# A change to a kernel

A Trainium2 kernel in raw Bass. Each change is traced through the code before it is run; then its result is given, and at the end why.

## The inputs

From the reference program:

~~~python
D_MODEL = 1024
BATCH = 1
SEQ = 1024
DEPTH = 2
DEC_BATCH = 8
DEC_SEQ = 4
PAST_LEN = 8192
PAGE_SIZE = 128
MIX_W = D_MODEL
N_MIXERS = 4
BRANCH_W = MIX_W // N_MIXERS
S5_CH = 16
S5_GROUPS = BRANCH_W // S5_CH
S5_STATE = 64
HGRN_HEADS = 4
HGRN_DK = 64
HGRN_DV = BRANCH_W // HGRN_HEADS
MLSTM_HEADS = 4
MLSTM_DH = BRANCH_W // MLSTM_HEADS
RET_HEADS = 4
RET_DK = 32
RET_DV = BRANCH_W // RET_HEADS
ROPE_BASE = 10000.0
CHUNK = 64
EPS = 1e-6
LOGI_PAD = -1e30
PROJ_SIZES = (
    BRANCH_W, BRANCH_W,
    HGRN_HEADS * HGRN_DK, HGRN_HEADS * HGRN_DK, BRANCH_W, BRANCH_W,
    BRANCH_W, BRANCH_W, BRANCH_W, BRANCH_W, MLSTM_HEADS, MLSTM_HEADS, BRANCH_W,
    RET_HEADS * RET_DK, RET_HEADS * RET_DK, BRANCH_W, BRANCH_W,
)
D_IN = sum(PROJ_SIZES)
kernel_name = 'hymba_style_s5_hgrn2_mlstm_retnet_step'
~~~

The reference program's inputs, by name, type and shape:

~~~text
x_prompt: float32 [1, 1024, 1024]
x_sample: float32 [8, 4, 1024]
state_s5_re: float32 [2, 8, 16, 64]
state_s5_im: float32 [2, 8, 16, 64]
state_hgrn: float32 [2, 8, 4, 64, 64]
state_mlstm_C: float32 [2, 8, 4, 64, 64]
state_mlstm_n: float32 [2, 8, 4, 64]
state_mlstm_m: float32 [2, 8, 4]
state_ret: float32 [2, 8, 4, 32, 64]
norm_w: float32 [2, 1024]
w_in: float32 [2, 1024, 3592]
w_out: float32 [2, 1024, 1024]
final_norm_w: float32 [1024]
s5_lambda_re: float32 [2, 16, 64]
s5_lambda_im: float32 [2, 16, 64]
s5_B_re: float32 [2, 16, 64, 16]
s5_B_im: float32 [2, 16, 64, 16]
s5_C_re: float32 [2, 16, 16, 64]
s5_C_im: float32 [2, 16, 16, 64]
s5_D: float32 [2, 256]
s5_log_dt: float32 [2, 16]
s5_w_glu: float32 [2, 256, 256]
hgrn_lb_logits: float32 [2, 256]
mlstm_b_i: float32 [2, 4]
mlstm_b_f: float32 [2, 4]
~~~

## The kernel

This version passes the check below. Parts that the changes do not touch are left out, as marked.

~~~python
from contextlib import ExitStack
import numpy as np
import concourse.bass as bass
from concourse import mybir
F32 = mybir.dt.float32
F32R = mybir.dt.float32r
U8 = mybir.dt.uint8
ALU = mybir.AluOpType
ACT = mybir.ActivationFunctionType
AX = mybir.AxisListType.X
P = 128
D = 1024
KT = D // P
SEQ, DEPTH, NB, DSEQ = 1024, 2, 8, 4
PAST = 8192
HALF = SEQ // 2
TS = NB * DSEQ
W = HALF + TS
WP = HALF + P
CH = 128
NCH = HALF // CH
WC = 264
D_IN = 3592
EPS = 1e-6
BLOCKS = [
# ... lines 26 to 33 left out
BLOCK = {b[0]: b for b in BLOCKS}
class Signal:
    def __init__(self, nc, ctx, name, keys, unit=1):
        self.sem = ctx.enter_context(nc.semaphore(name))
        self.name, self.unit, self.fired, self.keys = name, unit, set(), list(keys)
        self.value = {k: unit * (i + 1) for i, k in enumerate(self.keys)}
    def inc(self, key):
        assert key in self.value and key not in self.fired, (self.name, key)
        self.fired.add(key)
        return self.sem, self.unit
    def at(self, key):
        return self.sem, self.value[key]
class Chain:
    def __init__(self, nc, ctx, name):
        self.sem, self.n = ctx.enter_context(nc.semaphore(name)), 0
    def inc(self):
        self.n += 1
        return self.sem, 1
    def now(self):
        return self.sem, self.n
class Bank:
    def __init__(self, nc, ctx, name, uses, tensor):
        self.t = tensor
        self.full = Signal(nc, ctx, name + "_full", uses)
        self.free = Signal(nc, ctx, name + "_free", uses)
    def claim(self, pe, key):
        i = self.full.keys.index(key)
        if i:
            pe.wait_ge(*self.free.at(self.full.keys[i - 1]))
def pieces_of_block(n, name):
    odd = n % 2
    kinds = ([(j, m) for j in range(2) for m in range(1 + odd)] if BLOCK[name][3] == "ch"
             else [(t,) for t in range(NCH + odd)])
    return [(n, name) + k for k in kinds]
def weave(a, b):
    def groups(steps):
        out = []
        for x in steps:
            if out and (x[1] in ("A0", "A1", "P", "N", "u", "store") or x[1] is None or isinstance(x[1], tuple) and x[1][0] == "take"):
                out[-1].append(x)
            else:
                out.append([x])
        return out
# ... lines 77 to 88 left out
    def project(n, br, after=None):
        out, late = [], []
        for b in BLOCKS:
            if b[0][:2] == br and br in parts:
                ks = pieces_of_block(n, b[0])
                for k in ks:
                    out += [(("proj", n, b[0]), ("mm", k))] + late
                    late = [(("proj", n, b[0]), ("take", k))]
                late += (after or {}).get(b[0], [])
        return out + late
# ... lines 99 to 121 left out
    def norm(n):
        return [(("norm", n), t) for t in range(NCH + n % 2)]
    def outs(n):
        return [(("out", n), (n, b, t)) for b in range(4) for t in range(NCH + n % 2)]
    def s5set(l):
        return [(("s5set", l), x) for x in ("c", "v", "w", "s")] if "s5" in parts else []
    def s5(n, stages):
        return [(("s5", n), x) for x in stages] if "s5" in parts else []
# ... lines 130 to 150 left out
LEVELS = [64, 32, 16, 8, 4, 2, 1]
NL = len(LEVELS)
SLEV = [2, 1]
DLEV = [16, 8, 4, 2, 1]
DB = 32
CONST = {}
# ... lines 157 to 177 left out
    at, cols = 0, []
    for k, a in parts.items():
        a = np.asarray(a, np.float32)
        full = np.zeros((P, a.shape[1]), np.float32)
# ... lines 182 to 203 left out
def trunk_kernel(nc, inp, out, parts=("hg", "ml", "rt", "s5")):
    plan = make_plan(parts)
    ctx = ExitStack()
    with ctx:
        def sb(name, shape, dt=F32):
            return ctx.enter_context(nc.sbuf_tensor(name, shape, dt))
        def signal(name, keys, unit=1):
            return Signal(nc, ctx, name, keys, unit)
        def tiles_of(n):
            return range(NCH + n % 2)
        def chunk_len(c):
            return CH if c < NCH else TS
        def cols(c):
            return slice(c * CH, c * CH + chunk_len(c))
        def outs_of(n):
            return [(n, b, t) for b in range(4) for t in tiles_of(n)]
# ... lines 220 to 228 left out
        for s, part in plan:
# ... lines 230 to 246 left out
        def decayed_q(c):
            return ex.rearrange("p (a x) -> p a x", a=2) if c < NCH else hq2[:, :, 2 * HALF:2 * W]
        def mix_rows(br, n):
            if br == "hg" and n % 2:
                return [8, 9]
            return {"s5": [0, 1], "hg": [2, 3], "ml": [4, 5], "rt": [6, 7]}[br]
        def mix_order(n):
            return [k for br in ("s5", "hg", "ml", "rt") for k in mix_rows(br, n)]
        score_keys, upd_keys, aux_keys = [], [], []
        for s, part in plan:
# ... lines 257 to 285 left out
        psum = ctx.enter_context(nc.psum_tensor("psum", [P, 8, 512], F32))
        PB = [Bank(nc, ctx, f"proj{i}", [k for k in proj_uses if bank_of[k] == i], psum[:, i, :]) for i in range(3)]
        scores = Bank(nc, ctx, "scores", score_keys, psum[:, 3:5, :])
        outb = Bank(nc, ctx, "outb", mixes, psum[:, 5, :])
        aux = Bank(nc, ctx, "aux", aux_keys, psum[:, 6, :])
        upd = Bank(nc, ctx, "upd", upd_keys, psum[:, 7, :])
        const = sb("const", [P, inp["c_packed"].shape[1]])
        cm = sb("cm", [P, inp["c_masks"].shape[1]], U8)
        def C(name):
            at, rows, width = CONST[name]
            return const[0:rows, at:at + width]
        ident = C("ident")
# ... lines 298 to 311 left out
        ST = sb("ST", [P, 4, CH])
# ... lines 313 to 322 left out
        QE = sb("QE", [P, NL, 2, CH])
# ... lines 324 to 331 left out
            def __init__(self, name, size):
                self.t, self.at, self.size, self.name = sb(name, [P, size]), 0, size, name
            def take(self, *shape, rows=P):
                n = int(np.prod(shape))
                v = self.t[0:rows, self.at:self.at + n]
                self.at += n
                assert self.at <= self.size, (self.name, self.at)
                if len(shape) > 1:
                    names = "abcd"[:len(shape)]
                    v = v.rearrange(f"p ({' '.join(names)}) -> p {' '.join(names)}", **dict(zip(names[1:], shape[1:])))
                return v
        R1, R2 = Carve("r1", 8480), Carve("r2", 10200)
        cm_wide = R1.take(inp["c_masks"].shape[1])
        R1.at = 0
        hq, hk, hcum = R1.take(2 * W), R1.take(2 * W), R1.take(2 * W)
        hv, hgate = R1.take(5, 256), R1.take(5, 256)
        at = R1.at
        E = R1.take(10, 2 * CH)
        R1.at = at
        hf, hu = R1.take(2 * W), R1.take(2 * W)
        R1.at = 0
        rq, rk = R1.take(4, W), R1.take(W)
        rv, rgate = R1.take(5, 256), R1.take(5, 256)
        at = R1.at
        rtab, rtmp = R1.take(4, W), R1.take(2, HALF)
        R1.at = at
# ... lines 358 to 362 left out
        G_, SP_, M_, WK_, A_ = range(5)
        R2.at = 0
# ... lines 365 to 367 left out
        at = R2.at
        ct = [R2.take(8 * 9 * 16) for _ in range(2)]
        R2.at = at
        cWT = R2.take(8, 2, P)
        cK = cW.rearrange("p r q s c -> p (r q s c)")[0:16, :].rearrange("p (g x) -> p g x", g=16)
        R2.at = 0
        ux, U = R2.take(2, W), R2.take(16, 72)
        sG = R2.take(2, 8, 64)
        at = R2.at
        sX, sE = R2.take(2, 8, 65), R2.take(2, 8, 64)
        R2.at = at
        yT = R2.take(2, W)
        R2.at = at + 8 * 65 * 2 + 1024
        sMx = R2.take(16 * P)
        sWT, sT = sMx.rearrange("p (q r x) -> p q r x", q=8, r=2), sMx.rearrange("p (g x) -> p g x", g=16)
        at = R2.at
        sV = R2.take(2, 8, P)
        R2.at = at
        stmp = [R2.take(8, 64) for _ in range(2)]
        R2.at = at
        yg = R2.take(2, W)
        R2.at = at + 2048
        wglu = R2.take(2, 256)
        sX0 = R2.take(2, 8, NB)
        sXf = R2.take(2, 8, NB)
        Yall = sG.rearrange("p r q b -> p (r q b)")
        Ys = sb("Ys", [64, 16, NB])
        gt = U.rearrange("p g b -> p (g b)")[:, 0:2 * W].rearrange("p (j w) -> p j w", j=2)
        s5c = sb("s5c", [P, DEPTH, 3, 8])
        s5v = sb("s5v", [P, 26, 16])
        s5i = sb("s5i", [P, 16], mybir.dt.int32)
        s5x = sb("s5x", [P, 2, 8])
        s5d = sb("s5d", [P, DEPTH, 2])
        s5p = sb("s5p", [P, 2, 16, 9])
        Tm = nc.dram_tensor("Tm", (DEPTH, 16, P, P), F32, kind="Internal").ap()
        WTm = nc.dram_tensor("WTm", (DEPTH, P, 16 * P), F32, kind="Internal").ap()
        VTm = nc.dram_tensor("VTm", (DEPTH, P, 2, 8, P), F32, kind="Internal").ap()
        Em = nc.dram_tensor("Em", (DEPTH, P, 1024), F32, kind="Internal").ap()
        ud = nc.dram_tensor("ud", (256, W), F32, kind="Internal").ap()
        yd = nc.dram_tensor("yd", (256, W), F32, kind="Internal").ap()
        gate_of = {"hg": hgate, "rt": rgate, "ml": mgate}
        x1 = nc.dram_tensor("x1", (SEQ + TS, D), F32, kind="Internal").ap()
        x2 = nc.dram_tensor("x2", (SEQ + TS, D), F32, kind="Internal").ap()
        def x_rows(x, n, t):
            return x[n % 2 * HALF + t * P:n % 2 * HALF + (t + 1) * P, :] if t < NCH else x[SEQ:SEQ + TS, :]
        def x_src(n, t):
            if n >= 2:
                return x_rows(x1, n, t)
            return x_rows(inp["x_prompt"][0], n, t) if t < NCH else inp["x_sample"].rearrange("b s d -> (b s) d")
# ... lines 417 to 443 left out
        hg_mixes = [m for m in mixes if m[0] == "hg"]
# ... lines 445 to 471 left out
        s5n = [s for s in steps if s[0] == "s5"]
# ... lines 473 to 477 left out
        set_dve = signal("set_dve", [s + (i,) for s in s5sets for i in ("E", "V", "W")])
        set_out = signal("set_out", [s + (i,) for s in s5sets for i in range(11)], 16)
        set_zero = signal("set_zero", [(t, l) for t in range(1, 8) for l in range(DEPTH)], 16)
        s5_in = {i: signal(f"s5_in_{i}", s5n, 16) for i in ("E", "W", "G", "T", "V", "Y")}
        s5_u = signal("s5_u", [s + (i,) for s in s5n for i in range(8 + 4 * (s[1] % 2))], 16)
        s5_us = signal("s5_us", s5n, 16)
        s5_xi = signal("s5_xi", [s + (i, b) for s in s5n if s[1] % 2 for i in range(2) for b in range(NB)], 16)
        s5_y = signal("s5_y", [s + (i,) for s in s5n for i in range(8 + 4 * (s[1] % 2))], 16)
        s5_clear = signal("s5_clear", s5n)
        s5_rot = signal("s5_rot", s5n)
        s5_lin = signal("s5_lin", s5n)
        s5_act = signal("s5_act", [s + (i,) for s in s5n for i in ("sq", "tanh")])
        s5_dve = signal("s5_dve", [s + (i,) for s in s5n for i in ("skip", "cube", "gelu", "mixed")])
        s5_out = signal("s5_out", [s + (i, b) for s in s5n if s[1] % 2 for i in range(2) for b in ["p", *range(NB)]], 16)
        def piece_psum(key):
            if BLOCK[key[1]][3] == "ch":
                c0, width = (0, HALF) if key[0] % 2 == 0 else ((0, HALF // 2), (HALF // 2, W - HALF // 2))[key[3]]
                return PB[bank_of[key]].t[:, 0:width], c0, width
            lo, hi = (0, P) if key[2] < NCH else (P - TS, P)
            return PB[bank_of[key]].t[lo:hi, 0:BLOCK[key[1]][2]], key[2], hi - lo
        def before(keys, key, back=1):
            i = keys.index(key)
            return keys[i - back] if i >= back else None
        def split_after(s, part):
            if s[0] == "norm":
                return part == 1 and s[1] == 0
            i = None
            if s[0] == "proj" and part == ("mm", pieces_of_block(*s[1:])[0]):
                i = w_loads.index(s[1:]) + 1
            if s[0] == "out" and part[1:] == (3, 1):
                i = w_loads.index((s[1], "wo", 3)) + 1
            return i is not None and i < len(w_loads) and w_loads[i][1] != "wo"
        def levels(c):
            return LEVELS if c < NCH else SLEV
        def halves(ap, w):
            return ap.rearrange("p (m g w) -> p m g w", g=2, w=w)
        def chunk(buf, c):
            return buf[:, c * 2 * CH:c * 2 * CH + 2 * chunk_len(c)]
        def by_chunk(buf, j, at, ln, rows=slice(0, P)):
            hi = min(at + ln, HALF)
            main = buf[rows, 0:2 * HALF].rearrange("p (c j t) -> p c j t", j=2, t=CH)[:, at // CH:hi // CH, j]
            out = [(main, lambda v: v[:, 0:hi - at].rearrange("p (c t) -> p c t", t=CH))]
            if at + ln > HALF:
                out.append((buf[rows, 2 * HALF + j * TS:2 * HALF + (j + 1) * TS], lambda v: v[:, HALF - at:ln]))
            return out
# ... lines 523 to 525 left out
        def _(sp):
# ... lines 527 to 544 left out
            def load_until(i):
                while loads and len(w_loads) - len(loads) <= i:
                    load_weights()
# ... lines 548 to 560 left out
            def stored(n):
                for s in range(3):
                    ks = [k for k in out_pieces if k[0] <= n and oslot[k] == s]
                    sp.wait_ge(*xo_out[s].at(ks[-1]))
            def norm_weights(n):
                src = inp["final_norm_w"] if n == "final" else inp["norm_w"][n // 2]
                sp.dma_start(normw[:, :], src.rearrange("(o d) -> o d", o=1).broadcast_to([P, D])).then_inc(*nw_in.inc(n))
# ... lines 568 to 571 left out
            sp.dma_start(lb[:, 0:4].rearrange("p (l j) -> p l j", l=2),
                         inp["hgrn_lb_logits"].rearrange("l (j p) -> p l j", p=P)).then_inc(*const_in.inc(2))
            sp.dma_start(gb[:, 0:2], inp["mlstm_b_i"].rearrange("l h -> h l")).then_inc(*const_in.inc(3))
            sp.dma_start(gb[:, 2:4], inp["mlstm_b_f"].rearrange("l h -> h l")).then_inc(*const_in.inc(4))
            load_x((0, 1))
            load_until(1)
            if s5n:
                v3 = lambda i: s5v[:, i, :].rearrange("p (l q) -> p l q", l=DEPTH)
                for l in range(DEPTH):
                    sp.dma_start(v3(0)[:, l], inp["s5_lambda_re"][l].rearrange("(q a) p -> (a p) q", a=2)).then_inc(*vec_in.inc(4 * l))
                    sp.dma_start(v3(1)[:, l], inp["s5_lambda_im"][l].rearrange("(q a) p -> (a p) q", a=2)).then_inc(*vec_in.inc(4 * l + 1))
                    for a in range(2):
                        sp.dma_start(v3(2)[64 * a:64 * a + 64, l], inp["s5_log_dt"][l].rearrange("(o q a) -> a o q", a=2, o=1)[a].broadcast_to([64, 8])
                                     ).then_inc(*vec_in.inc(4 * l + 2 + a))
                sp.dma_start(s5d[:, :, :], inp["s5_D"].rearrange("l (j p) -> p l j", p=P)).then_inc(*vec_in.inc(8))
            def permuted(ap, t):
                a = ap.rearrange("(g c) w -> c g w", c=16)
                return a[:, :, t * 64:(t + 1) * 64] if t < 8 else a[:, :, HALF + (t - 8) * NB:HALF + (t - 7) * NB]
            for s, part in plan:
                if s[0] == "s5set" and part == "c":
                    l = s[1]
                    if l:
                        sp.wait_ge(*s5_dve.at(("s5", 0, "mixed")))
                    for ri, nm in enumerate(("re", "im")):
                        sp.dma_start(cB[:, ri], inp["s5_B_" + nm][l].rearrange("(q a) p c -> (a p) q c", a=2)).then_inc(*set_in.inc(s + (ri,)))
                        for d in range(2):
                            sp.dma_start(cCn[:, ri, :, 64 * d:64 * d + 64], inp["s5_C_" + nm][l].rearrange("(f g) c p -> (g c) f p", f=2)
                                         ).then_inc(*set_in.inc(s + (2 + 2 * ri + d,)))
                    for t in range(1, 8) if l == 0 else ():
                        z = mixT[0:16, :, :].rearrange("p k w -> p (k w)")[:, 0:16 * 16 * t].rearrange("p (g x) -> p g x", g=16)
# ... lines 602 to 616 left out
                elif s[0] == "s5" and part == "u":
# ... lines 618 to 635 left out
                    sp.wait_ge(*s5_us.at(s))
                    sp.wait_ge(*s5_clear.at(s))
                    for t in range(nt):
                        dst = U[16 * t:16 * t + 16, :, 0:64] if t < 8 else U[16 * (t - 4):16 * (t - 3), :, 64:72]
                        sp.dma_start(dst, permuted(ud, t)).then_inc(*s5_u.inc(s + (t,)))
                    if odd:
                        for ri, nm in enumerate(("re", "im")):
                            for b in range(NB):
                                v = inp["state_s5_" + nm][l, b].rearrange("(q a) p -> (a p) q", a=2)
                                sp.dma_start(sX0[:, ri, :, b], v).then_inc(*s5_xi.inc(s + (ri, b)))
                    sp.dma_start(wglu, inp["s5_w_glu"][l].rearrange("(k p) c -> p k c", p=P)).then_inc(*s5_in["G"].inc(s))
                elif s[0] == "s5" and part == "y":
                    n, l = s[1], s[1] // 2
                    sp.wait_ge(*scores.full.at(s + (0,)))
                    if n % 2:
                        sp.wait_ge(*upd.full.at(s + ("w",)))
# ... lines 652 to 654 left out
                elif s[0] == "s5" and part == "s":
# ... lines 656 to 663 left out
                        src = (Yall[16 * t:16 * t + 16, :].rearrange("p (g b) -> p g b", g=16) if t < 8
                               else Ys[16 * (t - 8):16 * (t - 7), :, :])
                        sp.dma_start(permuted(yd, t), src).then_inc(*s5_y.inc(s + (t,)))
                    sp.wait_ge(*s5_y.at(s + (nt - 1,)))
                    sp.dma_start(yT[:, :, 0:Wn], yd[:, 0:Wn].rearrange("(j p) w -> p j w", p=P)).then_inc(*s5_in["Y"].inc(s))
                    if odd:
                        for ri, nm in enumerate(("re", "im")):
                            sp.dma_start(out["p_s5_" + nm][l, 0].rearrange("(q a) p -> (a p) q", a=2), s5x[:, ri, :]).then_inc(*s5_out.inc(s + (ri, "p")))
                            for b in range(NB):
                                sp.dma_start(out["d_s5_" + nm][l, b].rearrange("(q a) p -> (a p) q", a=2), sXf[:, ri, :, b]).then_inc(*s5_out.inc(s + (ri, b)))
                elif s[0] == "norm":
                    n = s[1]
                    if part == 0:
                        if n >= 1:
                            sp.wait_ge(*rot_done.at(n - 1))
                        if n >= 2:
# ... lines 680 to 686 left out
                elif s[0] == "proj" and part == ("mm", pieces_of_block(*s[1:])[0]):
                    n = s[1]
                    load_until(w_loads.index(s[1:]) + 2)
                    if s[2] == "ml_ifg" and n % 2:
                        if n // 2:
                            sp.wait_ge(*pre_dve.at(("mlpre", n - 2, 0)))
                        sp.dma_start(m0[:, :], inp["state_mlstm_m"][n // 2].rearrange("b h -> h b")).then_inc(*m_in.inc(n // 2))
                    if s[2] == "rt_qk":
                        m = [m for m in hg_mixes if m[1] == n]
                        if m:
                            sp.wait_ge(*y_done.at(m[-1]))
                        else:
                            sp.wait_ge(*PB[bank_of[("norm", n, tiles_of(n)[-1], 1)]].full.at(("norm", n, tiles_of(n)[-1], 1)))
                        sp.dma_start(rtab, inp["c_rot"][n % 2].rearrange("p (k w) -> p k w", k=4)).then_inc(*tab_in.inc(n))
                elif s[0] == "mlpre" and part == "store" and s[1] % 2:
                    l = s[1] // 2
# ... lines 703 to 780 left out
        def _(pool):
# ... lines 782 to 786 left out
            def split_low():
                b = blocks.pop(0)
                prev = before(in_blocks, b, 2)
                if prev is not None:
                    pool.wait_ge(*PB[bank_of[last_piece[prev]]].full.at(last_piece[prev]))
                pool.wait_ge(*whi_done.at(b))
                width = BLOCK[b[1]][2]
                nc.gpsimd.tensor_tensor(wlo[:, hslot[b], :, 0:width], wraw[:, wslot[b], :, 0:width],
                                        whi[:, hslot[b], :, 0:width].bitcast(F32), ALU.subtract).then_inc(*wlo_done.inc(b))
            def power(k):
                s = tslot[k]
                pool.wait_ge(*ssq_done.at(k))
                nc.gpsimd.tensor_scalar(rstd[:, s:s + 1], ssq[:, s:s + 1], 1.0 / D, EPS, ALU.mult, ALU.add).then_inc(*pool_done.inc())
                pool.wait_ge(*pool_done.now())
                nc.gpsimd.tensor_tensor(rstd[:, s:s + 1], rstd[:, s:s + 1], epow[:, 0:1], ALU.pow).then_inc(*rstd_done.inc(k))
            for s, part in plan:
# ... lines 803 to 821 left out
                elif s in mixes and part == "N":
                    T = chunk_len(s[2])
# ... lines 824 to 831 left out
        def _(act):
# ... lines 833 to 835 left out
            def split_high():
                b = blocks.pop(0)
                prev = before(in_blocks, b, 2)
                if prev is not None:
                    act.wait_ge(*PB[bank_of[last_piece[prev]]].full.at(last_piece[prev]))
                act.wait_ge(*wr_in[wslot[b]].at(b))
                width = BLOCK[b[1]][2]
                nc.scalar.activation(whi[:, hslot[b], :, 0:width], wraw[:, wslot[b], :, 0:width], ACT.Copy).then_inc(*whi_done.inc(b))
            def square_sum(k):
                act.wait_ge(*xt_in[tslot[k]].at(k))
                prev = before(all_tiles, k, 2)
                if prev is not None:
                    act.wait_ge(*rstd_done.at(prev))
                r = P if k[1] != (NCH if k[0] != "final" else 2 * NCH) else TS
                if before(all_tiles, k):
                    act.wait_ge(*ssq_done.at(before(all_tiles, k)))
                nc.scalar.activation(th[0:r, :, :].rearrange("p a b -> p (a b)"), xt[0:r, tslot[k], :], ACT.Square,
                                     accum_out=ssq[0:r, tslot[k]:tslot[k] + 1]).then_inc(*ssq_done.inc(k))
# ... lines 854 to 857 left out
            def take_piece(k):
# ... lines 859 to 890 left out
                elif name == "ml_q":
                    act.wait_ge(*ml_clear.at(n))
                    for par in range(2):
                        r = slice(par * 64, par * 64 + 64)
                        nc.scalar.activation(mq[r, 2 * k[2] + par, at:at + ln], ps[r, :], ACT.Copy).then_inc(
                            *(done if par else act_done.inc()))
                elif name == "ml_k":
                    nc.scalar.activation(mk[:, k[2], at:at + ln], ps, ACT.Copy, scale=0.125).then_inc(*done)
                elif name == "ml_v":
                    nc.scalar.activation(mvv[0:ln, at, :, 0:64], ps.rearrange("p (h v) -> p h v", h=4), ACT.Copy).then_inc(*done)
                elif name == "ml_o":
                    nc.scalar.activation(mo[0:ln, at, :], ps, ACT.Tanh, scale=0.5).then_inc(*done)
                elif name == "s5_x":
                    hi = min(at + ln, HALF)
                    parts_ = [(at, hi, 8, 0)] + [(HALF, W, DSEQ, HALF)] * (at + ln > HALF)
                    for a, e, tau, base in parts_:
                        size = HALF if base == 0 else TS
                        dst = ux[:, k[2], base:base + size].rearrange("p (t b) -> p t b", t=tau)[:, :, (a - base) // tau:(e - base) // tau]
                        nc.scalar.activation(dst, ps[:, a - at:e - at].rearrange("p (b t) -> p t b", t=tau), ACT.Copy).then_inc(
                            *(done if a == parts_[-1][0] else act_done.inc()))
                elif name in ("hg_i", "rt_v"):
                    nc.scalar.activation((hv if name == "hg_i" else rv)[0:ln, at, :], ps, ACT.Copy).then_inc(*done)
            for s, part in plan:
                if s[0] == "norm":
# ... lines 915 to 924 left out
                    for g in range(2):
                        u = ("norm", n, t, g)
                        act.wait_ge(*PB[bank_of[u]].full.at(u))
                        nc.scalar.activation(hhi[:, 4 * g:4 * g + 4, t * P:t * P + r],
                                             PB[bank_of[u]].t.rearrange("p (k c) -> p k c", k=4)[:, :, 0:r],
                                             ACT.Copy).then_inc(*hhi_done.inc((n, t, g)))
                if split_after(s, part):
                    split_high()
                if s[0] == "proj" and part[0] == "take":
                    take_piece(part[1])
                elif s[0] == "s5set" and part == "c":
# ... lines 936 to 944 left out
                    for ri in range(2):
                        for f in range(2):
                            for a in range(2):
                                src = aux.t[64 * a:64 * a + 64, (2 * ri + f) * P:(2 * ri + f + 1) * P].rearrange("p (q a c) -> p q a c", q=4, a=2)[:, :, a, :]
                                fin = ri == f == a == 1
                                nc.scalar.activation(cCT[64 * a:64 * a + 64, ri, 4 * f:4 * f + 4, :], src, ACT.Copy).then_inc(
                                    *(aux.free.inc(s + ("C",)) if fin else act_done.inc()))
                elif s[0] == "s5set" and part == "w":
                    for ri in range(2):
                        act.wait_ge(*scores.full.at(s + (ri,)))
                        for b in range(2):
                            nc.scalar.activation(cWT[:, 4 * b:4 * b + 4, ri, :], scores.t[:, b, :].rearrange("p (q x) -> p q x", q=4), ACT.Copy).then_inc(
                                *(scores.free.inc(s + (ri,)) if b else act_done.inc()))
                    for r in range(2):
                        act.wait_ge(*scores.full.at(s + (2 + r,)))
                        for a in range(2):
                            dst = cK.rearrange("p (q a) x -> p q a x", a=2)[:, 4 * r:4 * r + 4, a, :]
                            nc.scalar.activation(dst, scores.t[0:16, a, :].rearrange("p (q x) -> p q x", q=4), ACT.Copy).then_inc(
                                *(scores.free.inc(s + (2 + r,)) if a else act_done.inc()))
                elif s[0] == "s5" and part == "y":
                    n = s[1]
                    odd = n % 2
                    k = s + (1,)
                    act.wait_ge(*scores.full.at(k))
                    if odd:
                        act.wait_ge(*aux.full.at(s + ("y",)))
                    Yv = Yall.rearrange("p (q a b) -> p q a b", q=8, a=2)
                    Ysv = Ys.rearrange("p (q a) b -> p q a b", a=2)
                    for a in range(2):
                        nc.scalar.activation(Yv[:, :, a, :], scores.t[:, a, :].rearrange("p (q b) -> p q b", q=8), ACT.Copy).then_inc(
                            *(scores.free.inc(k) if a else act_done.inc()))
                    if odd:
                        act.wait_ge(*upd.full.at(s + ("y",)))
                        nc.scalar.activation(Ysv[:, :, 0, :], upd.t[0:64, 0:8 * NB].rearrange("p (q b) -> p q b", q=8), ACT.Copy).then_inc(*upd.free.inc(s + ("y",)))
                        nc.scalar.activation(Ysv[:, :, 1, :], aux.t[0:64, 0:8 * NB].rearrange("p (q b) -> p q b", q=8), ACT.Copy).then_inc(*aux.free.inc(s + ("y",)))
                elif s[0] == "s5" and part == "g":
                    Wn = HALF + TS * (s[1] % 2)
                    act.wait_ge(*s5_dve.at(s + ("skip",)))
                    nc.scalar.activation(gt[:, :, 0:Wn], yT[:, :, 0:Wn], ACT.Square).then_inc(*s5_act.inc(s + ("sq",)))
                    act.wait_ge(*s5_dve.at(s + ("cube",)))
# ... lines 985 to 1037 left out
                elif s in mixes and part == "A0":
                    n, c = s[1:]
                    T = chunk_len(c)
# ... lines 1041 to 1069 left out
                elif s in mixes and part == "B0":
                    br, n, c = s
                    T = chunk_len(c)
# ... lines 1073 to 1104 left out
                elif s in mixes and part == "D":
                    br, n, c = s
                    T = chunk_len(c)
# ... lines 1108 to 1114 left out
        def _(dve):
            keep_phase = []
            def settle():
                dve.wait_ge(*dve_done.now())
# ... lines 1119 to 1134 left out
            def scale_rows(k):
                sl = tslot[k]
                r = P if k[1] != (NCH if k[0] != "final" else 2 * NCH) else TS
                dve.wait_ge(*rstd_done.at(k))
                nc.vector.scalar_tensor_tensor(xt[0:r, sl, :], xt[0:r, sl, :], rstd[0:r, sl:sl + 1], normw[0:r, :],
                                               ALU.mult, ALU.mult).then_inc(*h_done.inc(k))
# ... lines 1141 to 1186 left out
            for s, part in plan:
# ... lines 1188 to 1222 left out
                    def tt(o, a, b, op):
                        nc.vector.tensor_tensor(o, a, b, op).then_inc(*dve_done.inc())
# ... lines 1225 to 1240 left out
                    def ts(o, a, x, y, op0, op1=None):
                        (nc.vector.tensor_scalar(o, a, x, y, op0, op1) if op1 is not None else nc.vector.tensor_scalar(o, a, x, None, op0)).then_inc(*dve_done.inc())
                        settle()
# ... lines 1244 to 1262 left out
                        def less_turns(ph):
                            ts(T2, ph, 1 / (2 * np.pi), 12582912.0, ALU.mult, ALU.add)
                            ts(T2, T2, -12582912.0, None, ALU.add)
                            for piece in (6.28125, 2 * np.pi - 6.28125):
                                nc.vector.scalar_tensor_tensor(ph, T2, -piece, ph, ALU.mult, ALU.add).then_inc(*dve_done.inc())
                                settle()
# ... lines 1269 to 1373 left out
                elif s[0] == "s5" and part == "w":
                    n, l = s[1], s[1] // 2
                    odd = n % 2
                    def tt(o, a, b, op, inc=None):
                        nc.vector.tensor_tensor(o, a, b, op).then_inc(*(inc or dve_done.inc()))
                    if not odd:
                        if n:
                            dve.wait_ge(*s5_out.at(("s5", n - 1, 1, NB - 1)))
                        nc.vector.memset(s5x[:, :, :], 0.0).then_inc(*dve_done.inc())
                    wr, wi = (scores.t[:, i, :].rearrange("p (q b) -> p q b", q=8) for i in range(2))
                    Er, Ei = sE[:, 0], sE[:, 1]
                    t, u = stmp
                    dve.wait_ge(*s5_in["E"].at(s))
                    dve.wait_ge(*scores.full.at(s + (0,)))
# ... lines 1388 to 1398 left out
                    for i in range(2):
                        for q in range(8):
                            nc.vector.tensor_tensor_scan(sG[:, i, q, :], s5c[:, l, 2, q:q + 1].broadcast_to([P, 64]), sG[:, i, q, :],
                                                         s5x[:, i, q:q + 1], ALU.mult, ALU.add).then_inc(*dve_done.inc())
                    nc.vector.tensor_copy(sX[:, :, :, 0], s5x[:, :, :]).then_inc(*dve_done.inc())
                    settle()
                    tt(t, Er, sG[:, 0], ALU.mult)
# ... lines 1406 to 1410 left out
                    tt(u, Ei, sG[:, 0], ALU.mult)
                    settle()
                    tt(sX[:, 1, :, 1:65], t, u, ALU.subtract)
                    settle()
                    nc.vector.tensor_copy(s5x[:, :, :], sX[:, :, :, 64]).then_inc(*dve_done.inc())
                    if odd:
                        dve.wait_ge(*s5_xi.at(s + (1, NB - 1)))
                        dve.wait_ge(*upd.full.at(s + ("w",)))
                        A = [s5c[:, l, i, :].rearrange("p (q o) -> p q o", o=1).broadcast_to([P, 8, NB]) for i in range(2)]
                        t8, u8 = (x[:, :, 0:NB] for x in stmp)
                        ws = upd.t[:, 0:16 * NB].rearrange("p (r q b) -> p r q b", r=2, q=8)
                        for i, op in ((0, ALU.subtract), (1, ALU.add)):
                            settle()
                            tt(t8, A[0], sX0[:, i], ALU.mult)
                            tt(u8, A[1], sX0[:, 1 - i], ALU.mult)
                            settle()
                            tt(sXf[:, i], t8, u8, op)
                        settle()
                        tt(sXf, sXf, ws, ALU.add, upd.free.inc(s + ("w",)))
                        dve.wait_ge(*upd.free.at(s + ("w",)))
                    settle()
                    nc.vector.memset(small[0:1, 57:58], 0.0).then_inc(*s5_rot.inc(s))
                elif s[0] == "s5" and part == "g":
                    n, l = s[1], s[1] // 2
                    Wn = HALF + TS * (n % 2)
# ... lines 1436 to 1521 left out
                    def per_chunk(slot, lo, hi, w):
                        return rows[:, slot, lo:hi].rearrange("p (c w) -> p c w", w=w)
# ... lines 1524 to 1542 left out
                elif s in mixes and part == "A1":
# ... lines 1544 to 1549 left out
                    nc.vector.tensor_copy(hdec[:, c % 2, :, 0:nb], E[:, 8, 0:2 * T].rearrange("p (j t) -> p j t", j=2)[:, :, L - 1:T:L]).then_inc(*dve_done.inc())
                    for i, w in enumerate(levels(c)):
                        ks = [halves(v, w)[:, :, 0] for v in (E[:, i, 0:2 * T], chunk(hk, c))]
                        nc.vector.tensor_tensor(ks[0], ks[0], ks[1], ALU.mult).then_inc(*dve_done.inc())
                    nc.vector.tensor_tensor(E[:, 7, 0:2 * T], E[:, 7, 0:2 * T], chunk(hk, c), ALU.mult).then_inc(*dve_done.inc())
                    dve.wait_ge(*hg_pad.at(n))
                    q2 = hq2[:, :, c * 2 * CH:c * 2 * CH + 2 * T]
                    for i, w in enumerate(levels(c)):
                        e2 = E[:, i, 0:2 * T].rearrange("p (o m g w) -> p o m g w", o=1, g=2, w=w)[:, :, :, 1].broadcast_to([P, 2, T // w, w])
                        nc.vector.tensor_tensor(QE[:, i, :, 0:T].rearrange("p a (m w) -> p a m w", w=w), e2,
                                                q2.rearrange("p a (m g w) -> p a m g w", g=2, w=w)[:, :, :, 1], ALU.mult).then_inc(*dve_done.inc())
                    settle()
                    nc.vector.memset(small[0:1, 61:62], 0.0).then_inc(*hg_prod.inc(s))
                    if prev:
                        dve.wait_ge(*outb.full.at(prev))
                    nc.vector.tensor_tensor(decayed_q(c), E[:, 8, 0:2 * T].rearrange("p (o x) -> p o x", o=1).broadcast_to([P, 2, 2 * T]),
                                            q2, ALU.mult).then_inc(*hg_qd.inc(s))
                elif s in hg_mixes and part == "P":
                    c = s[2]
                    T = chunk_len(c)
# ... lines 1570 to 1573 left out
                    if c == NCH:
                        dve.wait_ge(*outb.full.at(before(mixes, s)))
                    dve.wait_ge(*scores.full.at(s + (0,)))
                    ls = DLEV if c < NCH else SLEV
# ... lines 1578 to 1593 left out
                elif s in mixes and part == "B0" and s[0] != "hg":
                    br, n, c = s
                    T = chunk_len(c)
                    prev = before(mixes, s)
                    stt = ST if c < NCH else STs
                    if prev:
                        dve.wait_ge(*outb.full.at(prev))
                    if br == "rt":
                        dve.wait_ge(*scores.full.at(s + (0,)))
# ... lines 1603 to 1617 left out
                elif s in mixes and part == "N":
# ... lines 1619 to 1662 left out
                    if nb == 1:
# ... lines 1664 to 1668 left out
                        else:
                            S = S_hg if br == "hg" else S_ml
# ... lines 1671 to 1724 left out
        def _(pe):
            pe.wait_ge(*const_in.at(4))
            pe.wait_ge(*pool_setup.at("all"))
            for s, part in plan:
# ... lines 1729 to 1774 left out
                elif s[0] == "s5set" and part == "w":
                    pe.wait_ge(*set_dve.at(s + ("W",)))
                    for ri in range(2):
                        scores.claim(pe, s + (ri,))
                        for q in range(8):
                            mm = nc.tensor.transpose(scores.t[:, q // 4, q % 4 * P:(q % 4 + 1) * P], cW[:, ri, q].rearrange("p s c -> p (s c)"), ident)
                        mm.then_inc(*scores.full.inc(s + (ri,)))
                    for r in range(2):
                        scores.claim(pe, s + (2 + r,))
# ... lines 1784 to 1790 left out
                elif s[0] == "s5" and part == "w":
# ... lines 1792 to 1802 left out
                    if odd:
                        upd.claim(pe, s + ("w",))
                        for ri in range(2):
                            for q in range(8):
                                for a in range(2):
                                    mm = nc.tensor.matmul(upd.t[64 * a:64 * a + 64, (8 * ri + q) * NB:(8 * ri + q + 1) * NB], sWT[:, q, ri, 64 * a:64 * a + 64],
                                                          U[:, 2 * q + a, 64:72], start=True, stop=True)
                        mm.then_inc(*upd.full.inc(s + ("w",)))
                elif s[0] == "s5" and part == "y":
                    odd = s[1] % 2
                    pe.wait_ge(*s5_in["T"].at(s))
                    pe.wait_ge(*s5_in["V"].at(s))
                    pe.wait_ge(*s5_rot.at(s))
                    scores.claim(pe, s + (1,))
# ... lines 1817 to 1819 left out
                            o = scores.t[:, a, q * 64:(q + 1) * 64]
                            nc.tensor.matmul(o, sT[:, 2 * q + a, :], U[:, 2 * q + a, 0:64], start=True, stop=False)
                            nc.tensor.matmul(o, sV[h, 0, q, :], sX[h, 0, q, 0:64], start=False, stop=False)
                            mm = nc.tensor.matmul(o, sV[h, 1, q, :], sX[h, 1, q, 0:64], start=False, stop=True)
                    mm.then_inc(*scores.full.inc(s + (1,)))
                    if odd:
                        for a, bank in enumerate((upd, aux)):
                            bank.claim(pe, s + ("y",))
                            h = slice(64 * a, 64 * a + 64)
                            for q in range(8):
                                o = bank.t[0:64, q * NB:(q + 1) * NB]
                                nc.tensor.matmul(o, sT[:, 2 * q + a, 64:128], U[:, 2 * q + a, 64:72], start=True, stop=False)
                                nc.tensor.matmul(o, sV[h, 0, q, 0:64], sX0[h, 0, q, :], start=False, stop=False)
                                mm = nc.tensor.matmul(o, sV[h, 1, q, 0:64], sX0[h, 1, q, :], start=False, stop=True)
# ... lines 1834 to 1869 left out
                    def v(h):
                        if br == "ml":
                            return mvv[0:T, c, h, :]
                        return (hv if br == "hg" else rv)[0:T, c, h * 64:h * 64 + 64]
                    def q(h):
                        if br == "hg":
                            return decayed_q(c)[:, h % 2, h // 2 * T:h // 2 * T + T]
                        return (rq if br == "rt" else mq)[:, h, cc]
                    def state(h, b=None):
                        j = 0 if br == "rt" else h // 2
                        if b is not None:
                            return sst[:, j, b, 0:dv]
                        return S_rt[:, :] if br == "rt" else (S_hg if br == "hg" else S_ml)[:, j, :]
# ... lines 1883 to 1886 left out
                            def score(o, i, k0, kn, q0, qn):
                                return nc.tensor.matmul(o.rearrange("p (a x) -> p a x", a=2), E[:, i, k0:k0 + kn], QE[:, i, :, q0:q0 + qn], start=True, stop=True)
# ... lines 1889 to 2004 left out
                elif s in mixes and part == "D":
                    br, n, c = s
                    T = chunk_len(c)
# ... lines 2008 to 2031 left out
OUTPUTS = {
# ... lines 2033 to 2040 left out
def kernel(**inputs):
    import concourse.bacc as bacc
    from concourse.bass_utils import run_bass_kernel_spmd
    nc = bacc.Bacc("TRN2", target_bir_lowering=False, num_devices=1, dynamic_dma_scratch_size=1024)
    packed, masks, rot = constants()
    arrays = {"c_packed": packed, "c_masks": masks, "c_rot": rot}
    arrays.update({k: np.ascontiguousarray(v) for k, v in inputs.items()})
    inp = {k: nc.dram_tensor("in_" + k, a.shape, mybir.dt.from_np(a.dtype), kind="ExternalInput").ap() for k, a in arrays.items()}
    out = {k: nc.dram_tensor("out_" + k, shape, F32, kind="ExternalOutput").ap() for k, shape in OUTPUTS.items()}
    trunk_kernel(nc, inp, out)
    r = run_bass_kernel_spmd(nc, [{"in_" + k: a for k, a in arrays.items()}], core_ids=[0])
    return tuple(r.results[0]["out_" + k] for k in OUTPUTS)
~~~

## The check

Each version is built for the chip and then run in the instruction-level simulator with its race detector on. The run must end, and the outputs must be finite and agree with the reference within bounds. A version can fail by a data race, a semaphore race, a deadlock, NaN or inf, wrong values, a read of memory that it has not written, or a refusal by the build. The simulator fills memory that was never written with NaN and refuses most reads of bytes that still belong to an earlier tile.

## Change 1, to the kernel above

~~~diff
--- before.py
+++ after.py
@@ -390,6 +390,7 @@
         wglu = R2.take(2, 256)
         sX0 = R2.take(2, 8, NB)
         sXf = R2.take(2, 8, NB)
+        state_rows = QE.rearrange("p l a t -> p (l a t)")[:, 0:6 * P].rearrange("p (k r x) -> p k r x", k=3, r=2)
         Yall = sG.rearrange("p r q b -> p (r q b)")
         Ys = sb("Ys", [64, 16, NB])
         gt = U.rearrange("p g b -> p (g b)")[:, 0:2 * W].rearrange("p (j w) -> p j w", j=2)
@@ -481,14 +482,16 @@
         s5_in = {i: signal(f"s5_in_{i}", s5n, 16) for i in ("E", "W", "G", "T", "V", "Y")}
         s5_u = signal("s5_u", [s + (i,) for s in s5n for i in range(8 + 4 * (s[1] % 2))], 16)
         s5_us = signal("s5_us", s5n, 16)
-        s5_xi = signal("s5_xi", [s + (i, b) for s in s5n if s[1] % 2 for i in range(2) for b in range(NB)], 16)
+        s5_xi = signal("s5_xi", [s + (i,) for s in s5n if s[1] % 2 for i in range(2)], 16)
+        s5_x0 = signal("s5_x0", [s for s in s5n if s[1] % 2])
+        s5_rows = signal("s5_rows", [s + (i,) for s in s5n if s[1] % 2 for i in ("d", "p")])
         s5_y = signal("s5_y", [s + (i,) for s in s5n for i in range(8 + 4 * (s[1] % 2))], 16)
         s5_clear = signal("s5_clear", s5n)
         s5_rot = signal("s5_rot", s5n)
         s5_lin = signal("s5_lin", s5n)
         s5_act = signal("s5_act", [s + (i,) for s in s5n for i in ("sq", "tanh")])
         s5_dve = signal("s5_dve", [s + (i,) for s in s5n for i in ("skip", "cube", "gelu", "mixed")])
-        s5_out = signal("s5_out", [s + (i, b) for s in s5n if s[1] % 2 for i in range(2) for b in ["p", *range(NB)]], 16)
+        s5_out = signal("s5_out", [s + (i, b) for s in s5n if s[1] % 2 for i in range(2) for b in "dp"], 16)
         def piece_psum(key):
             if BLOCK[key[1]][3] == "ch":
                 c0, width = (0, HALF) if key[0] % 2 == 0 else ((0, HALF // 2), (HALF // 2, W - HALF // 2))[key[3]]
@@ -639,10 +642,10 @@
                         dst = U[16 * t:16 * t + 16, :, 0:64] if t < 8 else U[16 * (t - 4):16 * (t - 3), :, 64:72]
                         sp.dma_start(dst, permuted(ud, t)).then_inc(*s5_u.inc(s + (t,)))
                     if odd:
+                        sp.wait_ge(*outb.full.at([m for m in hg_mixes if m[1] == n][-1]))
                         for ri, nm in enumerate(("re", "im")):
-                            for b in range(NB):
-                                v = inp["state_s5_" + nm][l, b].rearrange("(q a) p -> (a p) q", a=2)
-                                sp.dma_start(sX0[:, ri, :, b], v).then_inc(*s5_xi.inc(s + (ri, b)))
+                            v = inp["state_s5_" + nm][l].rearrange("b (q a) p -> (b q) (a p)", a=2)
+                            sp.dma_start(state_rows[0:64, 0, ri, :], v).then_inc(*s5_xi.inc(s + (ri,)))
                     sp.dma_start(wglu, inp["s5_w_glu"][l].rearrange("(k p) c -> p k c", p=P)).then_inc(*s5_in["G"].inc(s))
                 elif s[0] == "s5" and part == "y":
                     n, l = s[1], s[1] // 2
@@ -667,10 +670,10 @@
                     sp.wait_ge(*s5_y.at(s + (nt - 1,)))
                     sp.dma_start(yT[:, :, 0:Wn], yd[:, 0:Wn].rearrange("(j p) w -> p j w", p=P)).then_inc(*s5_in["Y"].inc(s))
                     if odd:
+                        sp.wait_ge(*s5_rows.at(s + ("p",)))
                         for ri, nm in enumerate(("re", "im")):
-                            sp.dma_start(out["p_s5_" + nm][l, 0].rearrange("(q a) p -> (a p) q", a=2), s5x[:, ri, :]).then_inc(*s5_out.inc(s + (ri, "p")))
-                            for b in range(NB):
-                                sp.dma_start(out["d_s5_" + nm][l, b].rearrange("(q a) p -> (a p) q", a=2), sXf[:, ri, :, b]).then_inc(*s5_out.inc(s + (ri, b)))
+                            sp.dma_start(out["d_s5_" + nm][l].rearrange("b (q a) p -> q b (a p)", a=2), state_rows[0:64, 1, ri, :].rearrange("(q b) x -> q b x", b=NB)).then_inc(*s5_out.inc(s + (ri, "d")))
+                            sp.dma_start(out["p_s5_" + nm][l, 0].rearrange("(q a) p -> q (a p)", a=2), state_rows[0:8, 2, ri, :]).then_inc(*s5_out.inc(s + (ri, "p")))
                 elif s[0] == "norm":
                     n = s[1]
                     if part == 0:
@@ -961,6 +964,10 @@
                             dst = cK.rearrange("p (q a) x -> p q a x", a=2)[:, 4 * r:4 * r + 4, a, :]
                             nc.scalar.activation(dst, scores.t[0:16, a, :].rearrange("p (q x) -> p q x", q=4), ACT.Copy).then_inc(
                                 *(scores.free.inc(s + (2 + r,)) if a else act_done.inc()))
+                elif s in s5_x0.value and part == "w":
+                    act.wait_ge(*upd.full.at(s + ("w",)))
+                    nc.scalar.activation(sX0.rearrange("p r q b -> p r b q"), upd.t[:, P:2 * P].rearrange("p (r b q) -> p r b q", r=2, b=NB),
+                                         ACT.Copy).then_inc(*s5_x0.inc(s))
                 elif s[0] == "s5" and part == "y":
                     n = s[1]
                     odd = n % 2
@@ -975,6 +982,8 @@
                             *(scores.free.inc(k) if a else act_done.inc()))
                     if odd:
                         act.wait_ge(*upd.full.at(s + ("y",)))
+                        nc.scalar.activation(state_rows[0:64, 1], upd.t[0:64, P:3 * P].rearrange("p (r x) -> p r x", r=2), ACT.Copy).then_inc(*s5_rows.inc(s + ("d",)))
+                        nc.scalar.activation(state_rows[0:8, 2], aux.t[0:8, P:3 * P].rearrange("p (r x) -> p r x", r=2), ACT.Copy).then_inc(*s5_rows.inc(s + ("p",)))
                         nc.scalar.activation(Ysv[:, :, 0, :], upd.t[0:64, 0:8 * NB].rearrange("p (q b) -> p q b", q=8), ACT.Copy).then_inc(*upd.free.inc(s + ("y",)))
                         nc.scalar.activation(Ysv[:, :, 1, :], aux.t[0:64, 0:8 * NB].rearrange("p (q b) -> p q b", q=8), ACT.Copy).then_inc(*aux.free.inc(s + ("y",)))
                 elif s[0] == "s5" and part == "g":
@@ -1378,7 +1387,7 @@
                         nc.vector.tensor_tensor(o, a, b, op).then_inc(*(inc or dve_done.inc()))
                     if not odd:
                         if n:
-                            dve.wait_ge(*s5_out.at(("s5", n - 1, 1, NB - 1)))
+                            dve.wait_ge(*s5_out.at(("s5", n - 1, 1, "p")))
                         nc.vector.memset(s5x[:, :, :], 0.0).then_inc(*dve_done.inc())
                     wr, wi = (scores.t[:, i, :].rearrange("p (q b) -> p q b", q=8) for i in range(2))
                     Er, Ei = sE[:, 0], sE[:, 1]
@@ -1414,7 +1423,7 @@
                     settle()
                     nc.vector.tensor_copy(s5x[:, :, :], sX[:, :, :, 64]).then_inc(*dve_done.inc())
                     if odd:
-                        dve.wait_ge(*s5_xi.at(s + (1, NB - 1)))
+                        dve.wait_ge(*s5_x0.at(s))
                         dve.wait_ge(*upd.full.at(s + ("w",)))
                         A = [s5c[:, l, i, :].rearrange("p (q o) -> p q o", o=1).broadcast_to([P, 8, NB]) for i in range(2)]
                         t8, u8 = (x[:, :, 0:NB] for x in stmp)
@@ -1553,6 +1562,8 @@
                         nc.vector.tensor_tensor(ks[0], ks[0], ks[1], ALU.mult).then_inc(*dve_done.inc())
                     nc.vector.tensor_tensor(E[:, 7, 0:2 * T], E[:, 7, 0:2 * T], chunk(hk, c), ALU.mult).then_inc(*dve_done.inc())
                     dve.wait_ge(*hg_pad.at(n))
+                    if c == 0 and ("s5", n - 1, 1, "p") in s5_out.value:
+                        dve.wait_ge(*s5_out.at(("s5", n - 1, 1, "p")))
                     q2 = hq2[:, :, c * 2 * CH:c * 2 * CH + 2 * T]
                     for i, w in enumerate(levels(c)):
                         e2 = E[:, i, 0:2 * T].rearrange("p (o m g w) -> p o m g w", o=1, g=2, w=w)[:, :, :, 1].broadcast_to([P, 2, T // w, w])
@@ -1807,6 +1818,9 @@
                                 for a in range(2):
                                     mm = nc.tensor.matmul(upd.t[64 * a:64 * a + 64, (8 * ri + q) * NB:(8 * ri + q + 1) * NB], sWT[:, q, ri, 64 * a:64 * a + 64],
                                                           U[:, 2 * q + a, 64:72], start=True, stop=True)
+                        for ri in range(2):
+                            pe.wait_ge(*s5_xi.at(s + (ri,)))
+                            mm = nc.tensor.transpose(upd.t[:, P + 64 * ri:P + 64 * ri + 64], state_rows[0:64, 0, ri, :], ident[0:64, 0:64])
                         mm.then_inc(*upd.full.inc(s + ("w",)))
                 elif s[0] == "s5" and part == "y":
                     odd = s[1] % 2
@@ -1823,8 +1837,12 @@
                             mm = nc.tensor.matmul(o, sV[h, 1, q, :], sX[h, 1, q, 0:64], start=False, stop=True)
                     mm.then_inc(*scores.full.inc(s + (1,)))
                     if odd:
+                        upd.claim(pe, s + ("y",))
+                        aux.claim(pe, s + ("y",))
+                        for ri in range(2):
+                            nc.tensor.transpose(aux.t[0:8, P + P * ri:2 * P + P * ri], s5x[:, ri, :], ident)
+                            nc.tensor.transpose(upd.t[0:64, P + P * ri:2 * P + P * ri], sXf[:, ri].rearrange("p q b -> p (q b)"), ident)
                         for a, bank in enumerate((upd, aux)):
-                            bank.claim(pe, s + ("y",))
                             h = slice(64 * a, 64 * a + 64)
                             for q in range(8):
                                 o = bank.t[0:64, q * NB:(q + 1) * NB]
~~~

### Trace

1. Hunks in order.
 - `state_rows`: a view of the first 768 columns of QE as [P, 3, 2, 128].
 - Signals: `s5_xi` shrinks to two keys per odd step, unit 16. `s5_x0` and `s5_rows` are new, unit 1. `s5_out` keys become (i, "d"/"p").
 - SP part "u": waits `outb.full` of the last hg mix, then two loads into `state_rows[0:64, 0, ri]`.
 - SP part "s": waits `s5_rows` "p", then two "d" and two "p" stores from slots 1 and 2.
 - ACT "w": copies upd columns 128:256 to sX0. ACT "y": two copies, upd and aux columns 128:384, to slots 1 and 2.
 - DVE: waits `s5_out` (1,"p"), `s5_x0`, and a new wait in hg A1 at c == 0.
 - PE "w": two transposes into upd columns 128:256, each behind an `s5_xi` wait. PE "y": both claims moved up, four transposes into aux and upd.

2. View size and shapes. QE is [128, 7, 2, 128], 1792 columns; 6*128 = 768 fits, with no new SBUF. The load source "b (q a) p -> (b q) (a p)" has strides 1024 for b and 128 for q, so (b q) merges to 64 rows of 128 contiguous floats. Row b*8+q becomes column b*8+q after the transpose, and the ACT copy reads (r b q) into sX0 viewed "p r b q". The old load put state[b, 2q+a, p] at partition 64a+p, place (ri, q, b); the new route gives the same value. Indices agree.

3. PSUM room and operands. A bank has 512 fp32 columns. In "w", matmuls fill 0:128 and transposes 128:192 and 192:256. In "y", matmuls fill 0:64 and transposes 128:256 and 256:384. Transposes of [64,128] use `ident[0:64, 0:64]`; those of [128,8] and [128,64] use full `ident`. Each output starts at partition 0. Could a later `start=True` erase the transposed data? The Trainium skill's PSUM page states that first_mm clears bits over the bank, not data. The accumulating groups run one after another after the transposes, so none is open when another starts. This holds.

4. PSUM engine overlap. In "w", ACT reads upd after `upd.full`; DVE's first upd read is behind `dve.wait_ge(*s5_x0.at(s))`, and `upd.free` is incremented by DVE's last add. So ACT and DVE do not read that bank together, and PE cannot reclaim it early. In "y", only ACT reads upd and aux, after `aux.full` and `upd.full`; `free` comes from the later ACT copies on the same FIFO engine.

5. Sources of the "y" transposes. s5x is last written by `tensor_copy(s5x, sX[..., 64])`, sXf by the add that increments `upd.free`. DVE waits on that and settles before `s5_rot.inc(s)`, and PE waits `s5_rot`. Those reads are closed. sX0 is read by PE in "y" after `s5_rot`, which follows `s5_x0`. Closed too.

6. QE lifetime. Load after hg n: SP waits `outb.full` of the last hg mix of n, whose scores came earlier on PE. Next overwrite: hg n+1 A1 at c == 0 waits `s5_out` (n, 1, "p") before the QE loop. For n = 1, keys in order are (0,d), (0,p), (1,d), (1,p), so the value is 64, the last key, and the stores are issued in another order only by name: the loop issues d then p for each ri, matching. Waiting on the last multiple demands all four. ACT's writes of slots 1 and 2 follow `upd.full` "y", hence `s5_xi`, hence the hg end. Ordered.

7. Can the SP wait on hg block things needed by hg? It sits in part "u", and PE "w" now waits on loads behind it. Whether "u" and "w" follow the last hg mix is decided in make_plan and weave, which are left out; no cycle is shown by the printed lines.

8. Now `s5_xi`. The keys at n = 1 are (s,0) with value 16 and (s,1) with value 32. SP issues
`sp.dma_start(state_rows[0:64, 0, ri, :], v).then_inc(*s5_xi.inc(s + (ri,)))`
for ri = 0 and then ri = 1 with no wait between. Both increments go to one semaphore. PE does
`pe.wait_ge(*s5_xi.at(s + (ri,)))`
inside the ri loop: first >= 16, then the transpose of slot ri = 0, then >= 32. Can 16 be reached without load 0 having landed? Both DMAs are in flight, each giving +16 in per-engine steps. The Trainium skill's DMA page says completion is not FIFO per issuing engine, and that with two DMAs in flight on one semaphore, a wait for the earlier count can pass on the later DMA's increments. So load 1's 16, or a mixture, can satisfy the wait for load 0, and the first transpose can read bytes not landed.

9. Is that covered elsewhere? Before the change the only wait was `s5_xi.at(s + (1, NB - 1))`, the total of all loads, which is unambiguous. The other printed waits on a multi-DMA signal, such as `s5_y.at(s + (nt - 1,))`, also take the last count. Between issue and PE's first wait, PE has other waits, such as `s5_u` and weights, but none printed is tied to these two loads, and they come after the U loads on SP. At n = 3 the values are 48 and 64, with the same shape: load 0 of n = 3 and load 1 of n = 3 compete for 48. The fault repeats at every odd step.

10. Output store. The "d" source `state_rows[0:64, 1, ri, :].rearrange("(q b) x -> q b x", b=NB)` steps 8 partitions in dim 0 and one whole partition in dim 1. The Trainium skill's DMA rules say that an SBUF-side pattern whose non-leading dim steps partitions builds but mis-addresses on the chip. How the simulator reads it is not shown. It happens in part "s", well after PE "w", and so would be a second fault. The "p" store uses 8 plain rows and is sound.

11. Weighing. The wait at 16 for the first of two unordered DMAs on one semaphore is met first, in "w" of n = 1, and is present on every schedule as an ambiguous wait. The "d" store's partition stepping comes later, and a plan-order hang cannot be shown. The forecast is that the race detector reports a semaphore race on `s5_xi`.

Verdict before the run: it fails with a semaphore race (chance of passing: 8 in 100).

### Result

The version was refused by the build.

~~~text
AssertionError: Cannot rearrange SBTensorHandle or PSumTensorHandle across different partitions
  line 2068, in kernel: trunk_kernel(nc, inp, out)
  line 528, in trunk_kernel: @block.sync
  line 675, in _: sp.dma_start(out["d_s5_" + nm][l].rearrange("b (q a) p -> q b (a p)", a=2), state_rows[0:64, 1, ri, :].rearrange("(q b) x -> q b x", b=NB)).then_inc(*s5_out.inc(s + (ri, "d")))
~~~

## Trying a fix

Step 10 found this fault: the refusal at line 675 is the "d" store's `state_rows[0:64, 1, ri, :].rearrange("(q b) x -> q b x", b=NB)`, which splits 64 partitions over two dims. A repair must supply plain rows in DRAM's (b q) order, so `sXf` has to be stored b-major. Step 8's early `s5_xi` wait needs mending too.

~~~diff
--- before.py
+++ after.py
@@ -390,5 +390,6 @@
         wglu = R2.take(2, 256)
         sX0 = R2.take(2, 8, NB)
-        sXf = R2.take(2, 8, NB)
+        sXb = R2.take(2, NB, 8)
+        sXf = sXb.rearrange("p r b q -> p r q b")
         state_rows = QE.rearrange("p l a t -> p (l a t)")[:, 0:6 * P].rearrange("p (k r x) -> p k r x", k=3, r=2)
         Yall = sG.rearrange("p r q b -> p (r q b)")
@@ -673,5 +674,5 @@
                         sp.wait_ge(*s5_rows.at(s + ("p",)))
                         for ri, nm in enumerate(("re", "im")):
-                            sp.dma_start(out["d_s5_" + nm][l].rearrange("b (q a) p -> q b (a p)", a=2), state_rows[0:64, 1, ri, :].rearrange("(q b) x -> q b x", b=NB)).then_inc(*s5_out.inc(s + (ri, "d")))
+                            sp.dma_start(out["d_s5_" + nm][l].rearrange("b (q a) p -> (b q) (a p)", a=2), state_rows[0:64, 1, ri, :]).then_inc(*s5_out.inc(s + (ri, "d")))
                             sp.dma_start(out["p_s5_" + nm][l, 0].rearrange("(q a) p -> q (a p)", a=2), state_rows[0:8, 2, ri, :]).then_inc(*s5_out.inc(s + (ri, "p")))
                 elif s[0] == "norm":
@@ -1820,5 +1821,5 @@
                                                           U[:, 2 * q + a, 64:72], start=True, stop=True)
                         for ri in range(2):
-                            pe.wait_ge(*s5_xi.at(s + (ri,)))
+                            pe.wait_ge(*s5_xi.at(s + (1,)))
                             mm = nc.tensor.transpose(upd.t[:, P + 64 * ri:P + 64 * ri + 64], state_rows[0:64, 0, ri, :], ident[0:64, 0:64])
                         mm.then_inc(*upd.full.inc(s + ("w",)))
@@ -1842,5 +1843,5 @@
                         for ri in range(2):
                             nc.tensor.transpose(aux.t[0:8, P + P * ri:2 * P + P * ri], s5x[:, ri, :], ident)
-                            nc.tensor.transpose(upd.t[0:64, P + P * ri:2 * P + P * ri], sXf[:, ri].rearrange("p q b -> p (q b)"), ident)
+                            nc.tensor.transpose(upd.t[0:64, P + P * ri:2 * P + P * ri], sXb[:, ri].rearrange("p b q -> p (b q)"), ident)
                         for a, bank in enumerate((upd, aux)):
                             h = slice(64 * a, 64 * a + 64)
~~~

The transpose now yields row 8*b + q, so the "d" store pairs 64 plain partitions with 64 rows of 128 floats, as the accepted load does. `sXb` takes the same 128 columns, and DVE keeps its (q, b) indices through a strided view with three free dims. PE waits for both loads' full count. The remaining risk is the order of the plan: the SP wait on `outb.full` or the new A1 wait could deadlock, and neither can be ruled out from printed lines. Chance of passing: 72 in 100.

The patched version passed the check.

The run confirms that the build accepts plain rows and that the check finds no hang in the plan's order; the patched version was not run on a chip. The patch cures the fault and keeps the change's batched transfers. The `s5_xi` hunk was not tested alone and gives up the first transpose's overlap with the second load. "must supply plain rows in DRAM's (b q) order" and "has to be stored b-major" are too strong: one store per q, from a slice of eight partitions, would also give plain rows.

## Why change 1 failed

The rule comes from the message: a rearrange of an SBUF or PSUM handle may not split or move its partition axis. The Trainium skill's DMA page gives the related restriction for the chip, that later dims of an SBUF-side pattern must not step partitions. Before the change each "d" store read `sXf[:, ri, :, b]`, with the partition axis whole and q on a free axis, so nothing had to be split.

On a chip. The build refuses this version, so no program exists and nothing reaches a chip.

The trace in hindsight. Step 10 found the faulty line but closed it wrongly: it assumed that the pattern "builds but mis-addresses" and ranked it "a second fault" to be met in part "s". The skill page does say that such a pattern builds and runs; here the builder refused the rearrange itself. The printed code pointed the other way: other rearranges of SBUF views keep `p` whole and in front, and partition subsets are taken by slices.

Steps 8 and 9 named a second fault, the wait at 16 for the first of two loads that share `s5_xi`. The skill page supports it, but no run shows it: the build stopped first, and the patched version already waits for both loads. Step 11's "is met first" was false, because a build refusal precedes any simulator finding, and its forecast of a race report did not come about. The plan-order hang that step 7 left open does not occur in the patched version, which keeps the same SP wait.

To carry over. When a change adds a rearrange of an SBUF or PSUM handle, check whether it splits or moves the partition axis, and treat that as a build refusal ahead of any race. Fix the layout in the free axes before the transpose, or take plain partition slices in separate transfers.
